# A change to a kernel

A Trainium2 kernel in Tile for eight cores. Each change is traced through the code before it is run; then its result is given, and at the end why.

## The inputs

From the reference program:

~~~python
D_MODEL = 1024
BATCH = 1
SEQ = 256
DEPTH = 1
N_HEADS = 8
HEAD_DIM = 128
ATTN_WIDTH = N_HEADS * HEAD_DIM
CONV_WIDTH = 1024
CONV_K = 3
MOBA_BLOCK = 256
MOBA_TOPK = 3
Q_CHUNK = 8
N_BUCKETS = 32
MAX_DISTANCE = 128
EPS = 1e-6
IN_WIDTHS = (ATTN_WIDTH, ATTN_WIDTH, ATTN_WIDTH, ATTN_WIDTH,
             CONV_WIDTH, CONV_WIDTH, CONV_WIDTH, CONV_WIDTH,
             D_MODEL, D_MODEL)
IN_COLS = sum(IN_WIDTHS)
IN_OFFSETS = tuple(int(o) for o in np.cumsum(IN_WIDTHS)[:-1])
kernel_name = "moba_shortconv_gated_hybrid_layer"
_drawn_inputs = setup_float32
def setup_float32(seed: int = 0) -> dict:
    key = jax.random.key(0)
    ks = jax.random.split(key, 13)
    nrm = jax.random.normal
    f32 = jnp.float32
    return {
        "x": nrm(ks[0], (BATCH, SEQ, D_MODEL), f32),
        "c": nrm(ks[1], (BATCH, D_MODEL), f32),
        "norm_g": 1.0 + 0.05 * nrm(ks[2], (DEPTH, D_MODEL), f32),
        "w_ada": 0.5 * D_MODEL ** -0.5 * nrm(ks[3], (DEPTH, D_MODEL, 3 * D_MODEL), f32),
        "b_ada": 0.1 * nrm(ks[4], (DEPTH, 3 * D_MODEL), f32),
        "w_in": D_MODEL ** -0.5 * nrm(ks[5], (DEPTH, D_MODEL, IN_COLS), f32),
        "conv_w": CONV_K ** -0.5 * nrm(ks[6], (DEPTH, CONV_K, CONV_WIDTH), f32),
        "w_o_attn": ATTN_WIDTH ** -0.5 * nrm(ks[7], (DEPTH, ATTN_WIDTH, D_MODEL), f32),
        "w_o_conv": CONV_WIDTH ** -0.5 * nrm(ks[8], (DEPTH, CONV_WIDTH, D_MODEL), f32),
        "w_out": D_MODEL ** -0.5 * nrm(ks[9], (DEPTH, D_MODEL, D_MODEL), f32),
        "rel_bias": 0.5 * nrm(ks[10], (N_BUCKETS, N_HEADS), f32),
        "final_g": 1.0 + 0.05 * nrm(ks[11], (D_MODEL,), f32),
    }
def setup_float32(seed=0):
    import zlib
    import numpy as np
    out = dict(_drawn_inputs(seed))
    spreads = {}
    factors = {'norm_g': 3.329, 'rel_bias': 4.818}
    for name, (base, spread) in spreads.items():
        noise = np.random.default_rng([zlib.crc32(name.encode()), seed]).standard_normal(out[name].shape)
        drawn = base * np.exp(spread * noise) if base else spread * noise
        out[name] = __import__('jax').numpy.asarray(drawn.astype(out[name].dtype))
    for name, factor in factors.items():
        out[name] = (out[name] * factor).astype(out[name].dtype)
    return out
def setup_inputs():
    return {k: jnp.asarray(v).astype(jnp.bfloat16) for k, v in setup_float32(0).items()}
~~~

## The kernel

This version passes the check below.

~~~python
import math
from contextlib import ExitStack
import ml_dtypes
import numpy as np
from concourse import bass, mybir
BF = mybir.dt.bfloat16
F32 = mybir.dt.float32
ALU = mybir.AluOpType
ACT = mybir.ActivationFunctionType
AX = mybir.AxisListType
MESH = ("core_a", "core_b", "hbm")
PAIR = ("core_a", "core_b")
MASK = -1.0e30
def input_shard_spec():
    return {
        "x": (None, MESH, None),
        "c": (None, MESH),
        "w_ada": (None, MESH, None),
        "conv_w": (None, None, PAIR),
        "w_o_attn": (None, PAIR, None),
        "w_o_conv": (None, PAIR, None),
        "w_out": (None, None, MESH),
        "rel_bias": (None, PAIR),
        "final_g": (MESH,),
    }
def _buckets(n):
    n = np.asarray(n)
    nf = np.maximum(n, 1).astype(np.float32)
    large = 16 + (np.log(nf / np.float32(16)) / np.float32(math.log(8.0)) * np.float32(16)).astype(np.int32)
    return np.where(n < 16, n, np.minimum(large, 31))
def _bucket_table():
    t = np.zeros((2, 33, 384), np.float32)
    for j in range(256):
        t[0, int(_buckets(255 - j)), j] = 1.0
    t[0, 32, 256:] = MASK
    t[1, 32, :] = MASK
    t[1, 32, 255] = 0.0
    return t.reshape(66, 384).astype(ml_dtypes.bfloat16)
def _role_table():
    t = np.zeros((2, 128, 4), np.float32)
    t[0, :, 0:3] = (1.0, 0.0, 128 ** -0.5)
    t[1, :, 0:3] = (0.0, 1.0, 1.0)
    return t.reshape(256, 4)
def _after(tc, later, earlier, why):
    tc.add_manual_dep(
        later.ins,
        earlier.ins.name,
        mybir.DependencyInfo(mybir.DependencyClass.Sync, mybir.DependencyReason.DATA),
        reason=why,
    )
def kernel(tc, ins, outs):
    nc = tc.nc
    out = outs[0]
    V, S, G, T, SY = nc.vector, nc.scalar, nc.gpsimd, nc.tensor, nc.sync
    x, c, norm_g, w_ada, b_ada, w_in = (ins[k] for k in ("x", "c", "norm_g", "w_ada", "b_ada", "w_in"))
    conv_w, w_oa, w_oc, w_out = (ins[k] for k in ("conv_w", "w_o_attn", "w_o_conv", "w_out"))
    rel_bias, final_g = ins["rel_bias"], ins["final_g"]
    oh_d = nc.inline_tensor(_bucket_table(), name="oh_tab")
    role_d = nc.inline_tensor(_role_table(), name="role_tab")
    groups = [list(range(8))]
    with (
        tc.sbuf_pool(name="sb", bufs=1) as sb,
        tc.psum_pool(name="ps", bufs=1) as ps,
    ):
        def bank(shape, dt, name):
            return ps.tile(shape, dt, name=name, tag="bank", bufs=8)
        def tile(shape, dt, name):
            return sb.tile(shape, dt, name=name)
        modp = tile([128, 16], F32, "modp")
        mod_all = tile([128, 8, 16], F32, "mod_all")
        gatep = tile([128, 8], F32, "gatep")
        gate_all = tile([128, 8, 8], F32, "gate_all")
        g_own = [tile([128, 2, 128], BF, f"g_own{t}") for t in range(2)]
        yp = tile([128, 2, 8, 128], BF, "yp")
        y_all = [tile([128, 8, 128], BF, f"y_all{t}") for t in range(2)]
        m_own = [tile([128, 128], BF, f"m_own{t}") for t in range(2)]
        m_all = [tile([128, 8, 128], BF, f"m_all{t}") for t in range(2)]
        z_own = [tile([128, 128], BF, f"z_own{t}") for t in range(2)]
        z_all = [tile([128, 8, 128], BF, f"z_all{t}") for t in range(2)]
        sq = [tile([128, 1], F32, f"sq{t}") for t in range(2)]
        sq_all = [tile([128, 8, 1], F32, f"sq_all{t}") for t in range(2)]
        xs = [tile([128, 128], BF, f"xs{i}") for i in range(2)]
        xa = [tile([128, 8, 128], BF, f"xa{i}") for i in range(2)]
        x32 = tile([32, 8, 128], BF, "x32")
        xo = tile([32, 8, 128], BF, "xo")
        shared = [t[:] for t in (mod_all, gate_all, *xa, xo, *y_all, *m_all, *z_all, *sq_all)]
        with tc.manual_schedule():
            S.preload_act_table_set("natural_log_exp_and_others")
            pida = S.partition_id()
            oh = tile([33, 384], BF, "oh")
            S.dma_start(out=oh[:], in_=oh_d[bass.ds((pida & 1) * 33, 33), :])
            rel = tile([33, 2], BF, "rel")
            V.memset(rel[:], 1.0)
            S.dma_start(out=rel[0:32, :], in_=rel_bias[:, :])
            ngr = tile([8, 128], BF, "ngr")
            S.dma_start(out=ngr[:], in_=norm_g[0].rearrange("(k p) -> k p", p=128))
            role = tile([128, 4], F32, "role")
            S.dma_start(out=role[:], in_=role_d[bass.ds((pida & 1) * 128, 128), :])
            ones = tile([128, 224], BF, "ones")
            V.memset(ones[:], 1.0)
            warm = tile([128, 512], BF, "warm")
            V.memset(warm[:], 0.0)
            wada = tile([128, 3072], BF, "wada")
            x16 = tile([128, 256], BF, "x16")
            SY.dma_start(out=x16[:], in_=x[0].rearrange("r (q f) -> (r q) f", q=4))
            SY.dma_start(out=wada[:, 0:1024], in_=w_ada[0][:, 0:1024])
            SY.dma_start(out=wada[:, 1024:2048], in_=w_ada[0][:, 1024:2048])
            ccol = tile([128, 1], BF, "ccol")
            G.dma_start(out=ccol[:], in_=c[0].unsqueeze(1))
            brow = tile([16, 128], BF, "brow")
            G.dma_start(out=brow[:], in_=b_ada[0][0:2048].rearrange("(k p) -> k p", p=128))
            stack = ExitStack()
            cc = stack.enter_context(tc.collective(replica_groups=groups, shared_outs=shared, sems=10))
            ident = tile([128, 128], BF, "ident")
            G.affine_select(
                out=ident[:], in_=ones[:, 0:128], pattern=[[-1, 128]], compare_op=ALU.is_equal, fill=0.0,
                base=0, channel_multiplier=1,
            )
            blk = tile([128, 32], F32, "blk")
            G.affine_select(
                out=blk[:], in_=ones[:, 0:32], pattern=[[-4, 32]], compare_op=ALU.is_ge, fill=0.0,
                base=0, channel_multiplier=1,
            )
            G.affine_select(
                out=blk[:], in_=blk[:], pattern=[[4, 32]], compare_op=ALU.is_ge, fill=0.0,
                base=3, channel_multiplier=-1,
            )
            eps = tile([128, 1], F32, "eps")
            V.memset(eps[:], 1e-6)
            def send(i, dst, src):
                cc.remote_dma_broadcast_einops(dst[:], src[:], remote_sem=cc.sems[i], repeat="R p f -> S p R f")
            def recv(i, dst):
                cc.wait_inc(cc.sems[i], 16, acquire=[dst[:]])
            pid = SY.partition_id()
            w_v = w_in[0].rearrange("(k p) n -> p k n", p=128)
            w4 = [tile([128, 8, 256], BF, f"w4_{i}") for i in range(4)]
            def load4(i, ks=slice(0, 8)):
                par = pid & 1
                off = (par * 5120, par * 5120 + 1024, par * 2048 + 2048, par * 4096 + 3072)[i]
                return SY.dma_start(out=w4[i][:, ks, :], in_=w_v[:, ks, bass.ds(off + (pid >> 1) * 256, 256)])
            load4(0)
            junk = tile([128, 512], BF, "junk")
            ms = tile([128, 1], F32, "ms")
            V.tensor_tensor_reduce(
                out=junk[:, 0:256], in0=x16[:], in1=x16[:], scale=1.0 / 1024.0, scalar=0.25e-6,
                op0=ALU.mult, op1=ALU.add, accum_out=ms[:],
            )
            pwarm = bank([128, 512], F32, "pwarm")
            def spin(n):
                T.matmul(pwarm[:, 0:n], lhsT=warm[:, 0:128], rhs=warm[:, 0:n], start=True, stop=True)
            for _ in range(4):
                spin(512)
            px = bank([128, 2, 128], BF, "px")
            for j in range(2):
                T.transpose(px[:, j, :], x16[:, j * 128 : (j + 1) * 128], ident[:])
            spin(256)
            pss = bank([128, 32], F32, "pss")
            T.matmul(pss[:], lhsT=ms[:].to_broadcast([128, 128]), rhs=blk[:], start=True, stop=True)
            e = tile([128, 1], F32, "e")
            S.activation(e[:], ccol[:], ACT.Exp, scale=-1.0)
            var = tile([128, 32], F32, "var")
            S.activation(var[:], pss[:], ACT.Ln)
            rs = tile([128, 32], F32, "rs")
            S.activation(rs[:], var[:], ACT.Exp, scale=-0.5)
            S.preload_act_table_set("exp_and_others")
            sc = tile([128, 1], BF, "sc")
            V.tensor_scalar(out=e[:], in0=e[:], scalar1=1.0, scalar2=None, op0=ALU.add)
            V.reciprocal(e[:], e[:])
            V.tensor_tensor(out=sc[:], in0=ccol[:], in1=e[:], op=ALU.mult)
            pm = bank([128, 16], F32, "pm")
            def cols(lo, n):
                for b in range(lo, lo + n):
                    T.matmul(pm[:, b : b + 1], lhsT=wada[:, b * 128 : (b + 1) * 128], rhs=sc[:], start=True, stop=True)
            spin(512)
            spin(512)
            pb = bank([128, 16], BF, "pb")
            T.transpose(pb[:], brow[:], ident[0:16, 0:16])
            cols(0, 8)
            cols(8, 8)
            b8 = tile([128, 16], F32, "b8")
            for i in range(2):
                V.tensor_tensor(
                    out=xs[i][:].rearrange("p (q c r) -> p q c r", q=2, c=2),
                    in0=px[:].rearrange("p c (r q) -> p q c r", q=4)[:, 2 * i : 2 * i + 2],
                    in1=rs[:].unsqueeze(1).unsqueeze(1).to_broadcast([128, 2, 2, 32]), op=ALU.mult,
                )
            V.tensor_scalar(out=b8[:], in0=pb[:], scalar1=0.125, scalar2=None, op0=ALU.mult)
            i_mod = V.scalar_tensor_tensor(out=modp[:], in0=pm[:], scalar=1.0, in1=b8[:], op0=ALU.mult, op1=ALU.add)
            send(8, xa[0], xs[0])
            send(0, mod_all, modp)
            send(9, xa[1], xs[1])
            recv(0, mod_all)
            for i in range(2):
                recv(8 + i, xa[i])
            rev = tile([128, 128], BF, "rev")
            G.affine_select(
                out=rev[:], in_=ones[:, 0:128], pattern=[[1, 128]], compare_op=ALU.is_equal, fill=0.0,
                base=-127, channel_multiplier=1,
            )
            sel = tile([32, 224], BF, "sel")
            G.affine_select(
                out=sel[:], in_=ones[0:32, :], pattern=[[-1, 224]], compare_op=ALU.is_equal, fill=0.0,
                base=96, channel_multiplier=1,
            )
            u = [tile([128, 258], BF, f"u{h}") for h in range(2)]
            for h in range(2):
                G.memset(u[h][:, 0:2], 0.0)
            pidv = V.partition_id()
            spin(512)
            spin(512)
            png = bank([128, 8], BF, "png")
            T.transpose(png[:], ngr[:], ident[0:8, 0:8])
            erow = tile([2, 384], BF, "erow")
            _after(tc, load4(1, slice(0, 4)), i_mod, "keep the first exchanges ahead of the weight stream")
            load4(1, slice(4, 8))
            rows = tile([14, 128], BF, "rows")
            SY.dma_start(out=rows[0:6, :], in_=conv_w[0].rearrange("j (h p) -> (j h) p", p=128))
            SY.dma_start(out=rows[6:14, :], in_=b_ada[0][2048:3072].rearrange("(k p) -> k p", p=128))
            load4(3)
            toep = tile([128, 2, 256], BF, "toep")
            pe2 = bank([2, 384], F32, "pe2")
            T.matmul(pe2[:], lhsT=rel[:], rhs=oh[:], start=True, stop=True)
            S.copy(erow[:], pe2[:])
            for _ in range(3):
                spin(512)
            ng = tile([128, 8], F32, "ng")
            V.tensor_copy(out=ng[:], in_=png[:])
            mods = tile([128, 16], F32, "mods")
            V.tensor_reduce(out=mods[:], in_=mod_all[:].rearrange("p r b -> p b r"), axis=AX.X, op=ALU.add)
            gs = tile([128, 8], F32, "gs")
            V.scalar_tensor_tensor(out=gs[:], in0=mods[:, 8:16], scalar=1.0, in1=ng[:], op0=ALU.add, op1=ALU.mult)
            hT = [tile([128, 256], BF, f"hT{k}") for k in range(8)]
            def modulate(k):
                src = xa[k // 4][:, :, (k % 4) * 32 : (k % 4 + 1) * 32]
                dst = hT[k][:].rearrange("p (R r) -> p R r", r=32)
                if k % 4 != 1:
                    V.tensor_scalar(
                        out=dst, in0=src, scalar1=gs[:, k : k + 1], scalar2=mods[:, k : k + 1], op0=ALU.mult, op1=ALU.add
                    )
                else:
                    S.activation(dst, src, ACT.Identity, scale=gs[:, k : k + 1], bias=mods[:, k : k + 1])
            for k in range(8):
                modulate(k)
            def proj(i, h, p=None, ks=range(8)):
                p = p or bank([128, 256], F32, f"pj{i}{h}")
                for k in ks:
                    T.matmul(
                        p[:], lhsT=w4[i][:, k, h * 128 : (h + 1) * 128], rhs=hT[k][:], start=(k == 0), stop=(k == 7)
                    )
                return p
            qT = [tile([128, 256], BF, f"qT{h}") for h in range(2)]
            kT = [tile([128, 256], BF, f"kT{h}") for h in range(2)]
            y0 = tile([128, 256], BF, "y0")
            pq = [bank([128, 256], F32, f"pq{h}") for h in range(2)]
            for k in range(8):
                for h in range(2):
                    proj(0, h, pq[h], (k,))
            for h in range(2):
                er = erow[h : h + 1, :]
                SY.dma_start(out=toep[:, h, :], in_=bass.AP(er.tensor, er.offset, [list(er.ap[0]), [1, 128], [1, 256]]))
            load4(2)
            SY.dma_start(out=x32[:], in_=x[0].rearrange("r (S f) -> r S f", f=128))
            SY.dma_start(out=wada[:, 2048:3072], in_=w_ada[0][:, 2048:3072])
            wm = [tile([128, 8, 128], BF, f"wm{i}") for i in range(2)]
            def load_m(i):
                SY.dma_start(out=wm[i][:], in_=w_v[:, :, bass.ds(pid * 128 + 8192 + i * 1024, 128)])
            wo = tile([128, 2, 1024], BF, "wo")
            with tc.If((pid & 1) == 0) as cmp:
                SY.dma_start(out=wo[:], in_=w_oa[0].rearrange("(h p) n -> p h n", p=128))
            with cmp.Else():
                SY.dma_start(out=wo[:], in_=w_oc[0].rearrange("(h p) n -> p h n", p=128))
            load_m(0)
            load_m(1)
            wout = tile([128, 8, 128], BF, "wout")
            SY.dma_start(out=wout[:], in_=w_out[0].rearrange("(k p) n -> p k n", p=128))
            fg = tile([128, 128], BF, "fg")
            SY.dma_start(out=fg[:], in_=final_g[:].unsqueeze(0).to_broadcast([128, 128]))
            for h in range(2):
                S.activation(qT[h][:], pq[h][:], ACT.Copy, scale=role[:, 2:3])
            p = proj(1, 0)
            prr = bank([128, 14], BF, "prr")
            T.transpose(prr[:], rows[:], ident[0:14, 0:14])
            V.tensor_copy(out=kT[0][:], in_=p[:])
            V.tensor_tensor(out=u[0][:, 2:258], in0=qT[0][:], in1=kT[0][:], op=ALU.mult)
            rt = tile([128, 14], F32, "rt")
            V.tensor_copy(out=rt[:], in_=prr[:])
            taps = tile([128, 6], F32, "taps")
            V.tensor_scalar(out=taps[:], in0=rt[:, 0:6], scalar1=role[:, 1:2], scalar2=None, op0=ALU.mult)
            dg = tile([128, 3, 128], BF, "dg")
            for j in range(3):
                G.tensor_scalar(
                    out=dg[:, j, :], in0=ident[:], scalar1=taps[:, 2 * j + 1 : 2 * j + 2], scalar2=None, op0=ALU.mult
                )
            S.activation(y0[:], u[0][:, 2:258], ACT.Identity, scale=taps[:, 4:5], bias=role[:, 0:1])
            p = proj(1, 1)
            V.tensor_copy(out=kT[1][:], in_=p[:])
            V.tensor_tensor(out=u[1][:, 2:258], in0=qT[1][:], in1=kT[1][:], op=ALU.mult)
            def tap(j):
                V.scalar_tensor_tensor(
                    out=y0[:], in0=u[0][:, j : j + 256], scalar=taps[:, 2 * j : 2 * j + 1], in1=y0[:],
                    op0=ALU.mult, op1=ALU.add,
                )
            tap(1)
            pg = [bank([128, 256], F32, f"pg{h}") for h in range(2)]
            proj(3, 0, pg[0], range(0, 4))
            nmax = [tile([128, 1], F32, f"nmax{j}") for j in range(4)]
            ssum = [tile([128, 2], F32, f"ssum{h}") for h in range(2)]
            dp = tile([128, 4, 128], BF, "dp")
            pp = [tile([128, 384], BF, f"pp{h}") for h in range(2)]
            seg = ((0, 128), (128, 384))
            for h in range(2):
                for t in range(2):
                    a, b = seg[t]
                    w = b - a
                    j = 2 * h + t
                    pl = bank([128, 256], F32, f"pl{j}")
                    T.matmul(pl[:, 0:w], lhsT=qT[h][:, t * 128 : (t + 1) * 128], rhs=kT[h][:, 0:w], start=True, stop=False)
                    T.matmul(pl[:, 0:w], lhsT=rev[:], rhs=toep[:, h, 256 - w : 256], start=False, stop=True)
                    V.tensor_reduce(out=nmax[j][:], in_=pl[:, 0:w], axis=AX.X, op=ALU.max, negate=True)
                    S.activation(
                        pp[h][:, a:b], pl[:, 0:w], ACT.Exp, bias=nmax[j][:], accum_out=ssum[h][:, t : t + 1]
                    )
            proj(3, 0, pg[0], range(4, 8))
            proj(3, 1, pg[1])
            tap(0)
            def norm(h):
                V.reciprocal(ssum[h][:], ssum[h][:])
                for t in range(2):
                    V.tensor_scalar(
                        out=dp[:, 2 * h + t, :], in0=ident[:], scalar1=ssum[h][:, t : t + 1], scalar2=None, op0=ALU.mult
                    )
            tg = [tile([128, 256], BF, f"tg{h}") for h in range(2)]
            sg = tile([128, 2, 256], BF, "sg")
            norm(0)
            for h in range(2):
                S.activation(tg[h][:], pg[h][:], ACT.Tanh, scale=0.5)
            norm(1)
            for h in range(2):
                V.scalar_tensor_tensor(out=sg[:, h, :], in0=tg[h][:], scalar=1.0, in1=pg[h][:], op0=ALU.add, op1=ALU.mult)
            V.tensor_tensor(out=sg[:, 0, :], in0=sg[:, 0, :], in1=y0[:], op=ALU.mult)
            vv = [tile([128, 256], BF, f"vv{t}") for t in range(2)]
            def values(t):
                pv = bank([128, 256], F32, f"pv{t}")
                for k in range(8):
                    T.matmul(
                        pv[:], lhsT=hT[k][:, t * 128 : (t + 1) * 128], rhs=w4[2][:, k, :], start=(k == 0), stop=(k == 7)
                    )
                S.copy(vv[t][:], pv[:])
            pT = [tile([128, 2, 128 * (t + 1)], BF, f"pT{t}") for t in range(2)]
            def weights(t):
                pt = bank([128, 2, 128 * (t + 1)], F32, f"pt{t}")
                for h in range(2):
                    for i in range(t + 1):
                        T.matmul(
                            pt[:, h, i * 128 : (i + 1) * 128], lhsT=pp[h][:, (t + i) * 128 : (t + i + 1) * 128],
                            rhs=dp[:, 2 * h + t, :], start=True, stop=True,
                        )
                S.copy(pT[t][:], pt[:])
            def mix(t):
                p = bank([128, 2, 128], F32, f"pa{t}")
                for h in range(2):
                    for i in range(t + 1):
                        T.matmul(
                            p[:, h, :], lhsT=vv[i][:, h * 128 : (h + 1) * 128], rhs=pT[t][:, h, i * 128 : (i + 1) * 128],
                            start=(i == 0), stop=(i == t),
                        )
                V.tensor_tensor(out=g_own[t][:], in0=p[:], in1=sg[:, :, t * 128 : (t + 1) * 128], op=ALU.mult)
            def project(t):
                for b in range(0, 8, 2):
                    p = bank([128, 2, 128], F32, f"yb{b}{t}")
                    for i in range(2):
                        for h in range(2):
                            T.matmul(
                                p[:, i, :], lhsT=wo[:, h, (b + i) * 128 : (b + i + 1) * 128], rhs=g_own[t][:, h, :],
                                start=(h == 0), stop=(h == 1),
                            )
                    if b % 4 == 0:
                        V.tensor_copy(out=yp[:, t, b : b + 2, :], in_=p[:])
                    else:
                        S.copy(yp[:, t, b : b + 2, :], p[:])
                cc.remote_dma_broadcast_einops(
                    y_all[t][:], yp[:, t], remote_sem=cc.sems[2 + t], rearrange="R p S f -> S p R f"
                )
            pmm = {}
            tm = [tile([128, 2, 128], BF, f"tm{t}") for t in range(2)]
            def mproj(t, i):
                pmm[t, i] = bank([128, 128], F32, f"pmm{t}{i}")
                for k in range(8):
                    T.matmul(
                        pmm[t, i][:], lhsT=wm[i][:, k, :], rhs=hT[k][:, t * 128 : (t + 1) * 128],
                        start=(k == 0), stop=(k == 7),
                    )
            def gate(t, i):
                return S.activation(tm[t][:, i, :], pmm[t, i][:], ACT.Tanh, scale=0.5)
            values(0)
            weights(0)
            weights(1)
            pc = bank([128, 256], F32, "pc")
            for j in range(3):
                T.matmul(pc[:], lhsT=dg[:, j, :], rhs=u[1][:, j : j + 256], start=(j == 0), stop=(j == 2))
            V.scalar_tensor_tensor(
                out=sg[:, 1, :], in0=pc[:], scalar=role[:, 0:1], in1=sg[:, 1, :], op0=ALU.add, op1=ALU.mult
            )
            mix(0)
            values(1)
            pgt = bank([128, 8], F32, "pgt")
            for b in range(8):
                o = 2048 + b * 128
                T.matmul(pgt[:, b : b + 1], lhsT=wada[:, o : o + 128], rhs=sc[:], start=True, stop=True)
            gb8 = tile([128, 8], F32, "gb8")
            V.tensor_scalar(out=gb8[:], in0=rt[:, 6:14], scalar1=0.25 * 0.125, scalar2=None, op0=ALU.mult)
            V.scalar_tensor_tensor(out=gatep[:], in0=pgt[:], scalar=0.25, in1=gb8[:], op0=ALU.mult, op1=ALU.add)
            cc.remote_dma_broadcast_einops(xo[:], x32[:], remote_sem=cc.sems[1], rearrange="R p S f -> S p R f")
            send(1, gate_all, gatep)
            cc.wait_inc(cc.sems[1], 32, acquire=[gate_all[:], xo[:]])
            project(0)
            mix(1)
            mproj(0, 0)
            gcf = tile([128, 1], F32, "gcf")
            V.tensor_reduce(
                out=gcf[:], in_=gate_all[:].rearrange("p r b -> p b r")[:, bass.ds(pidv, 1), :], axis=AX.X, op=ALU.add
            )
            gcol = tile([128, 1], BF, "gcol")
            V.tensor_copy(out=gcol[:], in_=gcf[:])
            project(1)
            pgb = bank([128, 128], F32, "pgb")
            T.matmul(pgb[:], lhsT=gcol[:].to_broadcast([128, 128]), rhs=ident[:], start=True, stop=True)
            wog = tile([128, 8, 128], BF, "wog")
            gb = tile([128, 128], BF, "gb")
            V.tensor_copy(out=gb[:], in_=pgb[:])
            V.tensor_tensor(out=wog[:], in0=wout[:], in1=gb[:].unsqueeze(1).to_broadcast([128, 8, 128]), op=ALU.mult)
            recv(2, y_all[0])
            recv(3, y_all[1])
            mproj(0, 1)
            gate(0, 0)
            gate(0, 1)
            def merge(t):
                mm = tile([128, 2, 128], BF, f"mm{t}")
                for o in range(2):
                    py = bank([128, 128], F32, f"py{t}{o}")
                    for j in range(4):
                        T.matmul(py[:], lhsT=ident[:], rhs=y_all[t][:, 2 * j + o, :], start=(j == 0), stop=(j == 3))
                    V.scalar_tensor_tensor(
                        out=mm[:, o, :], in0=tm[t][:, o, :], scalar=1.0, in1=py[:], op0=ALU.add, op1=ALU.mult
                    )
                V.tensor_tensor(out=m_own[t][:], in0=mm[:, 0, :], in1=mm[:, 1, :], op=ALU.add)
                send(4 + t, m_all[t], m_own[t])
            merge(0)
            mproj(1, 0)
            gate(1, 0)
            mproj(1, 1)
            i_tm = gate(1, 1)
            _after(tc, S.preload_act_table(ACT.Sqrt), i_tm, "table for the final norm")
            merge(1)
            for t in range(2):
                recv(4 + t, m_all[t])
            for t in range(2):
                p = bank([128, 128], F32, f"pz{t}")
                for i in range(4):
                    T.matmul(
                        p[:], lhsT=sel[:, 96 - 32 * i : 224 - 32 * i], rhs=xo[:, 4 * t + i, :], start=(i == 0), stop=False
                    )
                for k in range(8):
                    T.matmul(p[:], lhsT=m_all[t][:, k, :], rhs=wog[:, k, :], start=False, stop=(k == 7))
                V.tensor_tensor(out=z_own[t][:], in0=p[:], in1=fg[:], op=ALU.mult)
                send(6 + t, z_all[t], z_own[t])
                S.activation(junk[:, 0:128], p[:], ACT.Square, scale=1.0 / 32.0, accum_out=sq[t][:])
                send(6 + t, sq_all[t], sq[t])
            for t in range(2):
                cc.wait_inc(cc.sems[6 + t], 32, acquire=[z_all[t][:], sq_all[t][:]])
            out_v = out[0].rearrange("(t p) (r f) -> p t r f", p=128, f=128)
            fs = [tile([128, 1], F32, f"fs{t}") for t in range(2)]
            ob = [tile([128, 8, 128], BF, f"ob{t}") for t in range(2)]
            for t in range(2):
                V.tensor_reduce(out=fs[t][:], in_=sq_all[t][:, :, 0], axis=AX.X, op=ALU.add)
                S.activation(fs[t][:], fs[t][:], ACT.Sqrt, bias=eps[:])
                V.reciprocal(fs[t][:], fs[t][:])
                for i in range(t + 1):
                    n = 8 // (t + 1)
                    rs_ = slice(i * n, (i + 1) * n)
                    V.tensor_scalar(
                        out=ob[t][:, rs_], in0=z_all[t][:, rs_], scalar1=fs[t][:], scalar2=None, op0=ALU.mult
                    )
                    (SY, S)[i].dma_start(out=out_v[:, t, rs_], in_=ob[t][:, rs_])
            stack.close()
~~~

## The check

Each version is built for the chip and then run in the instruction-level simulator with its race detector on. The run must end, and the outputs must be finite and agree with the reference within bounds. A version can fail by a data race, a semaphore race, a deadlock, NaN or inf, wrong values, a read of memory that it has not written, or a refusal by the build. The simulator fills memory that was never written with NaN and refuses most reads of bytes that still belong to an earlier tile. Tile gives a tile its slot at its first write; tiles of one tag take their slots in the order in which the code first writes them, while other ready work may be reordered; a deadlock over slots is found when the kernel is built.

## Change 1, to the kernel above

~~~diff
--- before.py
+++ after.py
@@ -11,6 +11,7 @@
 MESH = ("core_a", "core_b", "hbm")
 PAIR = ("core_a", "core_b")
 MASK = -1.0e30
+CHUNKS = ((0, 128), (128, 64), (192, 64))
 def input_shard_spec():
     return {
         "x": (None, MESH, None),
@@ -71,14 +72,14 @@
         gatep = tile([128, 8], F32, "gatep")
         gate_all = tile([128, 8, 8], F32, "gate_all")
         g_own = [tile([128, 2, 128], BF, f"g_own{t}") for t in range(2)]
-        yp = tile([128, 2, 8, 128], BF, "yp")
-        y_all = [tile([128, 8, 128], BF, f"y_all{t}") for t in range(2)]
-        m_own = [tile([128, 128], BF, f"m_own{t}") for t in range(2)]
-        m_all = [tile([128, 8, 128], BF, f"m_all{t}") for t in range(2)]
-        z_own = [tile([128, 128], BF, f"z_own{t}") for t in range(2)]
-        z_all = [tile([128, 8, 128], BF, f"z_all{t}") for t in range(2)]
-        sq = [tile([128, 1], F32, f"sq{t}") for t in range(2)]
-        sq_all = [tile([128, 8, 1], F32, f"sq_all{t}") for t in range(2)]
+        yp = [tile([128, 8, n], BF, f"yp{i}") for i, (_, n) in enumerate(CHUNKS)]
+        y_all = [tile([128, 8, n], BF, f"y_all{i}") for i, (_, n) in enumerate(CHUNKS)]
+        m_own = [tile([128, n], BF, f"m_own{i}") for i, (_, n) in enumerate(CHUNKS)]
+        m_all = [tile([128, 8, n], BF, f"m_all{i}") for i, (_, n) in enumerate(CHUNKS)]
+        z_own = [tile([n, 128], BF, f"z_own{i}") for i, (_, n) in enumerate(CHUNKS)]
+        z_all = [tile([n, 8, 128], BF, f"z_all{i}") for i, (_, n) in enumerate(CHUNKS)]
+        sq = [tile([n, 1], F32, f"sq{i}") for i, (_, n) in enumerate(CHUNKS)]
+        sq_all = [tile([n, 8, 1], F32, f"sq_all{i}") for i, (_, n) in enumerate(CHUNKS)]
         xs = [tile([128, 128], BF, f"xs{i}") for i in range(2)]
         xa = [tile([128, 8, 128], BF, f"xa{i}") for i in range(2)]
         x32 = tile([32, 8, 128], BF, "x32")
@@ -110,7 +111,7 @@
             brow = tile([16, 128], BF, "brow")
             G.dma_start(out=brow[:], in_=b_ada[0][0:2048].rearrange("(k p) -> k p", p=128))
             stack = ExitStack()
-            cc = stack.enter_context(tc.collective(replica_groups=groups, shared_outs=shared, sems=10))
+            cc = stack.enter_context(tc.collective(replica_groups=groups, shared_outs=shared, sems=13))
             ident = tile([128, 128], BF, "ident")
             G.affine_select(
                 out=ident[:], in_=ones[:, 0:128], pattern=[[-1, 128]], compare_op=ALU.is_equal, fill=0.0,
@@ -186,12 +187,12 @@
                 )
             V.tensor_scalar(out=b8[:], in0=pb[:], scalar1=0.125, scalar2=None, op0=ALU.mult)
             i_mod = V.scalar_tensor_tensor(out=modp[:], in0=pm[:], scalar=1.0, in1=b8[:], op0=ALU.mult, op1=ALU.add)
-            send(8, xa[0], xs[0])
+            send(11, xa[0], xs[0])
             send(0, mod_all, modp)
-            send(9, xa[1], xs[1])
+            send(12, xa[1], xs[1])
             recv(0, mod_all)
             for i in range(2):
-                recv(8 + i, xa[i])
+                recv(11 + i, xa[i])
             rev = tile([128, 128], BF, "rev")
             G.affine_select(
                 out=rev[:], in_=ones[:, 0:128], pattern=[[1, 128]], compare_op=ALU.is_equal, fill=0.0,
@@ -213,9 +214,8 @@
             erow = tile([2, 384], BF, "erow")
             _after(tc, load4(1, slice(0, 4)), i_mod, "keep the first exchanges ahead of the weight stream")
             load4(1, slice(4, 8))
-            rows = tile([14, 128], BF, "rows")
-            SY.dma_start(out=rows[0:6, :], in_=conv_w[0].rearrange("j (h p) -> (j h) p", p=128))
-            SY.dma_start(out=rows[6:14, :], in_=b_ada[0][2048:3072].rearrange("(k p) -> k p", p=128))
+            rt = tile([128, 14], BF, "rt")
+            SY.dma_start(out=rt[:, 0:6].rearrange("p (j h) -> p j h", h=2), in_=conv_w[0].rearrange("j (h p) -> p j h", p=128))
             load4(3)
             toep = tile([128, 2, 256], BF, "toep")
             pe2 = bank([2, 384], F32, "pe2")
@@ -260,6 +260,7 @@
                 SY.dma_start(out=toep[:, h, :], in_=bass.AP(er.tensor, er.offset, [list(er.ap[0]), [1, 128], [1, 256]]))
             load4(2)
             SY.dma_start(out=x32[:], in_=x[0].rearrange("r (S f) -> r S f", f=128))
+            SY.dma_start(out=rt[:, 6:14], in_=b_ada[0][2048:3072].rearrange("(k p) -> p k", p=128))
             SY.dma_start(out=wada[:, 2048:3072], in_=w_ada[0][:, 2048:3072])
             wm = [tile([128, 8, 128], BF, f"wm{i}") for i in range(2)]
             def load_m(i):
@@ -277,24 +278,25 @@
             SY.dma_start(out=fg[:], in_=final_g[:].unsqueeze(0).to_broadcast([128, 128]))
             for h in range(2):
                 S.activation(qT[h][:], pq[h][:], ACT.Copy, scale=role[:, 2:3])
-            p = proj(1, 0)
-            prr = bank([128, 14], BF, "prr")
-            T.transpose(prr[:], rows[:], ident[0:14, 0:14])
-            V.tensor_copy(out=kT[0][:], in_=p[:])
-            V.tensor_tensor(out=u[0][:, 2:258], in0=qT[0][:], in1=kT[0][:], op=ALU.mult)
-            rt = tile([128, 14], F32, "rt")
-            V.tensor_copy(out=rt[:], in_=prr[:])
             taps = tile([128, 6], F32, "taps")
-            V.tensor_scalar(out=taps[:], in0=rt[:, 0:6], scalar1=role[:, 1:2], scalar2=None, op0=ALU.mult)
-            dg = tile([128, 3, 128], BF, "dg")
-            for j in range(3):
-                G.tensor_scalar(
-                    out=dg[:, j, :], in0=ident[:], scalar1=taps[:, 2 * j + 1 : 2 * j + 2], scalar2=None, op0=ALU.mult
+            y1 = tile([128, 256], BF, "y1")
+            for h in range(2):
+                p = proj(1, h)
+                if h == 1:
+                    V.tensor_scalar(out=taps[:], in0=rt[:, 0:6], scalar1=role[:, 1:2], scalar2=None, op0=ALU.mult)
+                V.tensor_copy(out=kT[h][:], in_=p[:])
+                V.tensor_tensor(out=u[h][:, 2:258], in0=qT[h][:], in1=kT[h][:], op=ALU.mult)
+                S.activation(
+                    (y0, y1)[h][:], u[h][:, 2:258], ACT.Identity, scale=taps[:, 4 + h : 5 + h], bias=role[:, 0:1]
                 )
-            S.activation(y0[:], u[0][:, 2:258], ACT.Identity, scale=taps[:, 4:5], bias=role[:, 0:1])
-            p = proj(1, 1)
-            V.tensor_copy(out=kT[1][:], in_=p[:])
-            V.tensor_tensor(out=u[1][:, 2:258], in0=qT[1][:], in1=kT[1][:], op=ALU.mult)
+            cv = [tile([128, 256], F32, f"cv{j}") for j in range(2)]
+            for j in range(2):
+                G.tensor_tensor(
+                    out=cv[j][:], in0=u[1][:, j : j + 256], in1=taps[:, 2 * j + 1 : 2 * j + 2].to_broadcast([128, 256]),
+                    op=ALU.mult,
+                )
+            G.tensor_tensor(out=cv[0][:], in0=cv[0][:], in1=cv[1][:], op=ALU.add)
+            G.tensor_tensor(out=y1[:], in0=y1[:], in1=cv[0][:], op=ALU.add)
             def tap(j):
                 V.scalar_tensor_tensor(
                     out=y0[:], in0=u[0][:, j : j + 256], scalar=taps[:, 2 * j : 2 * j + 1], in1=y0[:],
@@ -337,7 +339,8 @@
             norm(1)
             for h in range(2):
                 V.scalar_tensor_tensor(out=sg[:, h, :], in0=tg[h][:], scalar=1.0, in1=pg[h][:], op0=ALU.add, op1=ALU.mult)
-            V.tensor_tensor(out=sg[:, 0, :], in0=sg[:, 0, :], in1=y0[:], op=ALU.mult)
+            for h, y in enumerate((y0, y1)):
+                V.tensor_tensor(out=sg[:, h, :], in0=sg[:, h, :], in1=y[:], op=ALU.mult)
             vv = [tile([128, 256], BF, f"vv{t}") for t in range(2)]
             def values(t):
                 pv = bank([128, 256], F32, f"pv{t}")
@@ -364,23 +367,31 @@
                             p[:, h, :], lhsT=vv[i][:, h * 128 : (h + 1) * 128], rhs=pT[t][:, h, i * 128 : (i + 1) * 128],
                             start=(i == 0), stop=(i == t),
                         )
-                V.tensor_tensor(out=g_own[t][:], in0=p[:], in1=sg[:, :, t * 128 : (t + 1) * 128], op=ALU.mult)
-            def project(t):
+                for lo, n in CHUNKS:
+                    if lo // 128 == t:
+                        o = lo % 128
+                        V.tensor_tensor(
+                            out=g_own[t][:, :, o : o + n], in0=p[:, :, o : o + n], in1=sg[:, :, lo : lo + n], op=ALU.mult
+                        )
+            def project(c):
+                lo, n = CHUNKS[c]
+                g = g_own[lo // 128][:, :, lo % 128 : lo % 128 + n]
                 for b in range(0, 8, 2):
-                    p = bank([128, 2, 128], F32, f"yb{b}{t}")
+                    p = bank([128, 2, n], F32, f"yb{b}{c}")
                     for i in range(2):
                         for h in range(2):
                             T.matmul(
-                                p[:, i, :], lhsT=wo[:, h, (b + i) * 128 : (b + i + 1) * 128], rhs=g_own[t][:, h, :],
+                                p[:, i, :], lhsT=wo[:, h, (b + i) * 128 : (b + i + 1) * 128], rhs=g[:, h, :],
                                 start=(h == 0), stop=(h == 1),
                             )
                     if b % 4 == 0:
-                        V.tensor_copy(out=yp[:, t, b : b + 2, :], in_=p[:])
+                        V.tensor_copy(out=yp[c][:, b : b + 2, :], in_=p[:])
                     else:
-                        S.copy(yp[:, t, b : b + 2, :], p[:])
+                        S.copy(yp[c][:, b : b + 2, :], p[:])
                 cc.remote_dma_broadcast_einops(
-                    y_all[t][:], yp[:, t], remote_sem=cc.sems[2 + t], rearrange="R p S f -> S p R f"
+                    y_all[c][:], yp[c][:], remote_sem=cc.sems[2 + c], rearrange="R p S f -> S p R f"
                 )
+                recv(2 + c, y_all[c])
             pmm = {}
             tm = [tile([128, 2, 128], BF, f"tm{t}") for t in range(2)]
             def mproj(t, i):
@@ -395,14 +406,12 @@
             values(0)
             weights(0)
             weights(1)
-            pc = bank([128, 256], F32, "pc")
-            for j in range(3):
-                T.matmul(pc[:], lhsT=dg[:, j, :], rhs=u[1][:, j : j + 256], start=(j == 0), stop=(j == 2))
-            V.scalar_tensor_tensor(
-                out=sg[:, 1, :], in0=pc[:], scalar=role[:, 0:1], in1=sg[:, 1, :], op0=ALU.add, op1=ALU.mult
-            )
             mix(0)
             values(1)
+            project(0)
+            mix(1)
+            mproj(0, 0)
+            gate(0, 0)
             pgt = bank([128, 8], F32, "pgt")
             for b in range(8):
                 o = 2048 + b * 128
@@ -413,73 +422,64 @@
             cc.remote_dma_broadcast_einops(xo[:], x32[:], remote_sem=cc.sems[1], rearrange="R p S f -> S p R f")
             send(1, gate_all, gatep)
             cc.wait_inc(cc.sems[1], 32, acquire=[gate_all[:], xo[:]])
-            project(0)
-            mix(1)
-            mproj(0, 0)
+            project(1)
+            project(2)
             gcf = tile([128, 1], F32, "gcf")
             V.tensor_reduce(
                 out=gcf[:], in_=gate_all[:].rearrange("p r b -> p b r")[:, bass.ds(pidv, 1), :], axis=AX.X, op=ALU.add
             )
             gcol = tile([128, 1], BF, "gcol")
             V.tensor_copy(out=gcol[:], in_=gcf[:])
-            project(1)
             pgb = bank([128, 128], F32, "pgb")
+            mproj(0, 1)
+            gate(0, 1)
             T.matmul(pgb[:], lhsT=gcol[:].to_broadcast([128, 128]), rhs=ident[:], start=True, stop=True)
+            gb = tile([128, 128], BF, "gb")
+            S.copy(gb[:], pgb[:])
             wog = tile([128, 8, 128], BF, "wog")
-            gb = tile([128, 128], BF, "gb")
-            V.tensor_copy(out=gb[:], in_=pgb[:])
+            def merge(c):
+                lo, n = CHUNKS[c]
+                t, q = lo // 128, slice(lo % 128, lo % 128 + n)
+                mm = tile([128, 2, n], BF, f"mm{c}")
+                for o in range(2):
+                    py = bank([128, n], F32, f"py{c}{o}")
+                    for j in range(4):
+                        T.matmul(py[:], lhsT=ident[:], rhs=y_all[c][:, 2 * j + o, :], start=(j == 0), stop=(j == 3))
+                    V.scalar_tensor_tensor(
+                        out=mm[:, o, :], in0=tm[t][:, o, q], scalar=1.0, in1=py[:], op0=ALU.add, op1=ALU.mult
+                    )
+                V.tensor_tensor(out=m_own[c][:], in0=mm[:, 0, :], in1=mm[:, 1, :], op=ALU.add)
+                send(5 + c, m_all[c], m_own[c])
+                recv(5 + c, m_all[c])
+            merge(0)
             V.tensor_tensor(out=wog[:], in0=wout[:], in1=gb[:].unsqueeze(1).to_broadcast([128, 8, 128]), op=ALU.mult)
-            recv(2, y_all[0])
-            recv(3, y_all[1])
-            mproj(0, 1)
-            gate(0, 0)
-            gate(0, 1)
-            def merge(t):
-                mm = tile([128, 2, 128], BF, f"mm{t}")
-                for o in range(2):
-                    py = bank([128, 128], F32, f"py{t}{o}")
-                    for j in range(4):
-                        T.matmul(py[:], lhsT=ident[:], rhs=y_all[t][:, 2 * j + o, :], start=(j == 0), stop=(j == 3))
-                    V.scalar_tensor_tensor(
-                        out=mm[:, o, :], in0=tm[t][:, o, :], scalar=1.0, in1=py[:], op0=ALU.add, op1=ALU.mult
-                    )
-                V.tensor_tensor(out=m_own[t][:], in0=mm[:, 0, :], in1=mm[:, 1, :], op=ALU.add)
-                send(4 + t, m_all[t], m_own[t])
-            merge(0)
             mproj(1, 0)
             gate(1, 0)
             mproj(1, 1)
             i_tm = gate(1, 1)
             _after(tc, S.preload_act_table(ACT.Sqrt), i_tm, "table for the final norm")
             merge(1)
-            for t in range(2):
-                recv(4 + t, m_all[t])
-            for t in range(2):
-                p = bank([128, 128], F32, f"pz{t}")
-                for i in range(4):
+            merge(2)
+            for c, (lo, n) in enumerate(CHUNKS):
+                p = bank([n, 128], F32, f"pz{c}")
+                for i in range(n // 32):
                     T.matmul(
-                        p[:], lhsT=sel[:, 96 - 32 * i : 224 - 32 * i], rhs=xo[:, 4 * t + i, :], start=(i == 0), stop=False
+                        p[:], lhsT=sel[:, 96 - 32 * i : 96 - 32 * i + n], rhs=xo[:, lo // 32 + i, :],
+                        start=(i == 0), stop=False,
                     )
                 for k in range(8):
-                    T.matmul(p[:], lhsT=m_all[t][:, k, :], rhs=wog[:, k, :], start=False, stop=(k == 7))
-                V.tensor_tensor(out=z_own[t][:], in0=p[:], in1=fg[:], op=ALU.mult)
-                send(6 + t, z_all[t], z_own[t])
-                S.activation(junk[:, 0:128], p[:], ACT.Square, scale=1.0 / 32.0, accum_out=sq[t][:])
-                send(6 + t, sq_all[t], sq[t])
-            for t in range(2):
-                cc.wait_inc(cc.sems[6 + t], 32, acquire=[z_all[t][:], sq_all[t][:]])
-            out_v = out[0].rearrange("(t p) (r f) -> p t r f", p=128, f=128)
-            fs = [tile([128, 1], F32, f"fs{t}") for t in range(2)]
-            ob = [tile([128, 8, 128], BF, f"ob{t}") for t in range(2)]
-            for t in range(2):
-                V.tensor_reduce(out=fs[t][:], in_=sq_all[t][:, :, 0], axis=AX.X, op=ALU.add)
-                S.activation(fs[t][:], fs[t][:], ACT.Sqrt, bias=eps[:])
-                V.reciprocal(fs[t][:], fs[t][:])
-                for i in range(t + 1):
-                    n = 8 // (t + 1)
-                    rs_ = slice(i * n, (i + 1) * n)
-                    V.tensor_scalar(
-                        out=ob[t][:, rs_], in0=z_all[t][:, rs_], scalar1=fs[t][:], scalar2=None, op0=ALU.mult
-                    )
-                    (SY, S)[i].dma_start(out=out_v[:, t, rs_], in_=ob[t][:, rs_])
+                    T.matmul(p[:], lhsT=m_all[c][:, k, :], rhs=wog[:, k, :], start=False, stop=(k == 7))
+                V.tensor_tensor(out=z_own[c][:], in0=p[:], in1=fg[0:n, :], op=ALU.mult)
+                send(8 + c, z_all[c], z_own[c])
+                S.activation(junk[0:n, 0:128], p[:], ACT.Square, scale=1.0 / 32.0, accum_out=sq[c][:])
+                send(8 + c, sq_all[c], sq[c])
+                cc.wait_inc(cc.sems[8 + c], 32, acquire=[z_all[c][:], sq_all[c][:]])
+            fs = [tile([n, 1], F32, f"fs{c}") for c, (_, n) in enumerate(CHUNKS)]
+            ob = [tile([n, 8, 128], BF, f"ob{c}") for c, (_, n) in enumerate(CHUNKS)]
+            for c, (lo, n) in enumerate(CHUNKS):
+                V.tensor_reduce(out=fs[c][:], in_=sq_all[c][:, :, 0], axis=AX.X, op=ALU.add)
+                S.activation(fs[c][:], fs[c][:], ACT.Sqrt, bias=eps[0:n, :])
+                V.reciprocal(fs[c][:], fs[c][:])
+                V.tensor_scalar(out=ob[c][:], in0=z_all[c][:], scalar1=fs[c][:], scalar2=None, op0=ALU.mult)
+                SY.dma_start(out=out[0][lo : lo + n].rearrange("p (r f) -> p r f", f=128), in_=ob[c][:])
             stack.close()
~~~

### Trace

1. The diff, hunk by hunk.
- `CHUNKS = ((0, 128), (128, 64), (192, 64))` is new.
- `yp`, `y_all`, `m_own`, `m_all`, `z_own`, `z_all`, `sq`, `sq_all` become three tiles each, sized by `n`.
- `sems=10` becomes `sems=13`.
- The `xa` exchanges move from semaphores 8, 9 to 11, 12.
- `rows` is removed; `rt` becomes a BF tile [128, 14], columns 0:6 loaded by DMA from `conv_w`.
- A second DMA loads `rt[:, 6:14]` from `b_ada`.
- `prr`, the transpose and `dg` are removed; a loop over `h` writes `taps`, `kT`, `u`, `y0`, `y1`; GpSimd builds `cv` and adds into `y1`.
- `sg[:, h, :]` is multiplied by `y0` and `y1`.
- `mix` and `project` work per chunk; `recv(2 + c, ...)` moves into `project`.
- The `pc` block is removed; `project(0)`, `mix(1)`, `mproj(0, 0)`, `gate(0, 0)` move earlier.
- `merge`, the `pz` loop and the output loop work per chunk, on semaphores 5 to 10.

2. Semaphores. Index 0 serves `mod_all`, 1 serves `xo` and `gate_all` (two sends, wait 32), 2 to 4 `y_all`, 5 to 7 `m_all`, 8 to 10 `z_all` with `sq_all` (two sends, wait 32), 11 and 12 `xa`. Thirteen indices, none used by two exchanges, which matches `sems=13`. Each `recv` follows its own send, so no wait precedes the send that feeds it.

3. The two DMAs into `rt`. Per core `conv_w[0]` is [3, 256]. The view `"j (h p) -> p j h"` is [128, 3, 2] with steps 1, 256, 128. The destination view of `rt[:, 0:6]` is [128, 3, 2], column `2j + h`, the same order as the old `(j h)`. The `b_ada` view `"(k p) -> p k"` is [128, 8] with steps 1, 128. Both sides are bf16, so no cast is asked of the SP queue. Is a strided last dimension legal? The Trainium skill, "DMA: Bandwidth & Descriptors", states that it lowers to one descriptor per element: 768 and 1024 elements over 16 engines, 48 and 64 each, far under 65,535. Whether the builder refuses such a pattern, the Trainium skill does not say. This remains an open possibility of refusal, not a finding.

4. Who writes `taps` before its first read? `taps = tile([128, 6], F32, "taps")` is a new tile. Its only writer is
`V.tensor_scalar(out=taps[:], in0=rt[:, 0:6], scalar1=role[:, 1:2], ...)`, which stands under `if h == 1:`.
Trip h = 0: `proj(1, 0)`; the `if` is skipped; `kT[0]` is copied; `u[0][:, 2:258]` is written; then `S.activation(y0[:], u[0][:, 2:258], ACT.Identity, scale=taps[:, 4:5], bias=role[:, 0:1])` reads column 4 of `taps`.
Trip h = 1: `proj(1, 1)`; `taps` is written; `kT[1]`, `u[1]`; the activation into `y1` reads `taps[:, 5:6]`.
The old code wrote `taps` directly above the `y0` activation. Now the read on trip 0 is traced before any write. Dependencies follow the traced access history, so the read has no producer to wait for, and the later write is at most ordered behind it as write-after-read. No memset or DMA touches `taps` under that name. The activation into `y0` therefore reads bytes that were never written, on all eight cores, on every schedule.

5. What follows from that read. A tile gets its slot at its first write, and `taps` has none at this point in the trace. If the builder checks for a read before the first write, the build stops; the Trainium skill does not say that it does. If the kernel builds, the simulator meets a scale operand in unwritten memory: either the read is refused, or NaN enters `y0`. On even cores `role[:, 1:2]` is 0, yet that zero only reaches `taps` on trip 1, so `u * NaN + 1` is NaN there too. From `y0` it would pass through `tap(1)`, `tap(0)`, `sg[:, 0, :]`, `g_own`, `yp` and the exchanges to every output row. The first event in that chain is the read itself.

6. The GpSimd block. `cv[j] = u[1][:, j : j + 256] * taps[:, 2j + 1]`, columns 1 and 3, after the write on trip 1. All operands are in SBUF. `u[1][:, 0:2]` is covered by `G.memset(u[h][:, 0:2], 0.0)`. The adds are elementwise on the same 128 partitions, so each Q7 core reads the part of `cv` that it wrote. `y1` equals tap 2 times `u` plus `role[:, 0:1]` plus taps 0 and 1, which is the old `pc + role[:, 0:1]`. The removed `pc` and `dg` blocks carried no explicit wait. Legality of mixed bf16 and F32 inputs with a broadcast operand on GpSimd: the Trainium skill does not say.

7. Chunk indices. `mix(0)` selects (0, 128); `mix(1)` selects (128, 64) with `o = 0` and (192, 64) with `o = 64`, so `g_own[1]` is fully written. `project(0)` follows `mix(0)`; `project(1)` and `project(2)` follow `mix(1)` and read columns 0:64 and 64:128. In `project` the group `i = 0` stops before `i = 1` starts, so no group stays open across a start in its bank.
`merge(0)` reads `tm[0]` after `gate(0, 0)` and `gate(0, 1)`; `merge(1)` and `merge(2)` read `tm[1]` after both `gate(1, ·)`. `wog` is written after `merge(0)` and first read in the `pz` loop.

8. The `pz` loop. c = 0: `sel[:, 96:224]` down to `sel[:, 0:128]`, `xo` slots 0 to 3. c = 1: `sel[:, 96:160]`, `sel[:, 64:128]`, slots 4, 5. c = 2: the same windows, slots 6, 7. `sel` has a one at column `96 + p`, which lands at output row `p` for i = 0 and `32 + p` for i = 1, inside 64 rows. `fg[0:n]`, `junk[0:n]`, `eps[0:n]` start at partition 0. Output rows 0:128, 128:192, 192:256 cover the sequence once. The new exchanges of 64-partition tiles still wait for 16 per send; what the collective helper adds per send for such tiles is not in the printed lines.

9. PSUM slots. `prr` and `pc` are gone. `pgb` is declared before `mproj(0, 1)` but written after it; slots go by first write, so `pmm01` comes first, and its reader `gate(0, 1)` needs nothing later. Every new bank tile is read right after its matmuls, and `pmm00` is now freed earlier by `gate(0, 0)`. No cycle over the eight slots appears.

10. Ranking. The read of `taps[:, 4:5]` on trip h = 0 is certain and shown by printed lines. A refusal by the build, over the strided DMAs or over the read without a writer, would come earlier but rests on unknown builder behaviour. NaN is the consequence if the read is tolerated. The version is expected to fail at the activation into `y0`, as a read of memory never written.

Verdict before the run: it reads memory that it has not written, or goes out of bounds (chance of passing: 2 in 100).

### Result

The version read memory that it had not written, or went out of bounds.

~~~text
concourse.bass_interp.WorkerFailure: Worker process crashed during simulation: 1 (exit code 1), 2 (exit code 1), 3 (exit code 1), 4 (exit code 1), 5 (exit code 1), 6 (exit code 1), 7 (exit code 1), 8 (exit code 1)
Worker 1 raised RuntimeError: Attempt to read data for sbuf tensor taps_331 (id: 94) accessed memory that's uninitialized
(The other workers' errors are in this exception's `raised`, and on stderr.)
~~~

## Trying a fix

Step 4 found this fault. The message's `taps_331` is the tile `taps`, and the failing read is `scale=taps[:, 4 + h : 5 + h]` on trip 0. Its only writer must run on the first trip, so the guard `h == 1` becomes `h == 0`.

~~~diff
--- before.py
+++ after.py
@@ -283,5 +283,5 @@
             for h in range(2):
                 p = proj(1, h)
-                if h == 1:
+                if h == 0:
                     V.tensor_scalar(out=taps[:], in0=rt[:, 0:6], scalar1=role[:, 1:2], scalar2=None, op0=ALU.mult)
                 V.tensor_copy(out=kT[h][:], in_=p[:])
~~~

All six columns of `taps` are now written before the activation into `y0`, `tap` and the GpSimd products read them. The writer needs only `role` and `rt[:, 0:6]`, whose DMA stands earlier. The kernel built before, so the remaining risks lie behind the first stop: semaphore counts for the 64-partition exchanges, a race among the moved transfers, or the bf16 rounding of `y1`. None shows in the code. Chance of passing: 86 in 100.

The patched version passed the check.

The run confirms that the build and the simulator accept the kernel once `taps` is written on trip 0; the patched version was not run on a chip. The patch cures the fault and gives up no part of the change: `taps` is now written after `proj(1, 0)`. "Its only writer must run on the first trip" is too narrow: the writer could also stand above the loop, since it needs only `rt` and `role`.

## Why change 1 failed

The rule comes from the code and the message: a read is ordered only behind writes traced before it, and a `scale=` read of bytes with no earlier writer is refused. In the kernel before the change, the `y0` activation was protected by the `taps` write traced above it.

A chip would be harmed too (not run): the code gives `y0` a scale made of leftover SBUF bytes, which replaces tap 2 of `y0` on odd cores and, unless those bytes are zero, corrupts the constant 1 on even cores.

The trace in hindsight. The forecast before the first run was right. Step 4 decided it, by running both trips of the `h` loop and finding the read of `taps[:, 4:5]` ahead of the only write. One detail of step 4 is inexact: the old `taps` write was above the `y0` activation but not directly above it, since the `dg` loop stood between them; the argument does not depend on this.

The first result settles step 5: the build did not stop on the read without a writer, and the simulator refused the read instead of passing NaN on. The patched version keeps the strided DMAs into `rt` (step 3), the GpSimd operands (step 6) and the 64-partition exchanges waiting 16 per send (step 8), so the build and the simulator accept these. No second fault showed behind the first.

To carry over. When straight-line code is folded into a loop and a tile's only write is placed under a condition on the loop index, run the first trip by hand and check that the write is traced before the first read, including reads as `scale=`, `bias=` or `scalar=` operands.
